# A change to a kernel

A Trainium2 kernel in Tile for eight cores. Each change is traced through the code before it is run; then its result is given, and at the end why.

## The inputs

From the reference program:

~~~python
D_MODEL = 2048
BATCH = 1
SEQ = 256
DEPTH = 1
N_MEM = 256
D_MIX = 2 * D_MODEL
D_SSD = D_MIX // 2
D_SC = D_MIX - D_SSD
SSD_HEADDIM = 64
SSD_HEADS = D_SSD // SSD_HEADDIM
SSD_GROUPS = 4
SSD_STATE = 128
SSD_CONV = 4
SSD_CHUNK = 256
D_XBC = D_SSD + 2 * SSD_GROUPS * SSD_STATE
DT_MIN = 1e-3
DT_MAX = 1e-1
SC_CONV = 3
SC_GROUPS = 16
XA_HEADS = 4
XA_HEADDIM = 128
D_XA = XA_HEADS * XA_HEADDIM
D_FF = ((8 * D_MODEL + 3 * 256 - 1) // (3 * 256)) * 256
NORM_EPS = 1e-5
D_IN_PROJ = D_SSD + D_XBC + SSD_HEADS + 3 * D_SC
IN_SPLITS = [D_SSD,
             D_SSD + D_XBC,
             D_SSD + D_XBC + SSD_HEADS,
             D_SSD + D_XBC + SSD_HEADS + D_SC,
             D_SSD + D_XBC + SSD_HEADS + 2 * D_SC]
kernel_name = "hybrid_ssd_shortconv_memxattn_trunk"
~~~

## The kernel

This version passes the check below.

~~~python
from contextlib import ExitStack
import concourse.bass as bass
from concourse import mybir
bf = mybir.dt.bfloat16
f32 = mybir.dt.float32
h16 = mybir.dt.float16
u16 = mybir.dt.uint16
AF = mybir.ActivationFunctionType
OP = mybir.AluOpType
X = mybir.AxisListType.X
ET = mybir.EngineType
G8 = [list(range(8))]
EPS = 1e-5
def input_shard_spec():
    c = ("core_a", "core_b", "hbm")
    h = ("core_a", "core_b")
    return {
        "w_out": (None, None, c),
        "w_q": (None, c, None),
        "w_k": (None, None, h),
        "w_v": (None, None, h),
        "w_o": (None, None, c),
        "w_gate": (None, None, c),
        "w_up": (None, None, c),
        "w_down": (None, None, c),
        "sc_conv_w": (None, None, c),
        "sc_norm": (None, c),
        "ssd_norm": (None, c),
        "norm_xa": (None, c),
        "norm_ffn": (None, c),
        "norm_final": (c,),
        "dt_bias": (None, c),
        "a_log": (None, c),
        "d_skip": (None, c),
    }
def kernel(tc, ins, outs):
    nc = tc.nc
    out = outs[0]
    V, S, T, GP, SY = nc.vector, nc.scalar, nc.tensor, nc.gpsimd, nc.sync
    xd, wi = ins["x"], ins["w_in"]
    with ExitStack() as ctx:
        P = ctx.enter_context(tc.sbuf_pool(name="pers", bufs=1))
        W = ctx.enter_context(tc.sbuf_pool(name="work", bufs=2))
        PS = ctx.enter_context(tc.psum_pool(name="psum", bufs=1))
        ctx.enter_context(tc.manual_schedule(engines={ET.PE, ET.Activation, ET.SP}))
        def t(shape, dt, name, tag=None):
            return P.tile(shape, dt, name=name, tag=tag or name)
        def w(shape, dt, tag, bufs=2):
            return W.tile(shape, dt, name=tag, tag=tag, bufs=bufs)
        def fw(n=256):
            return W.tile([128, n], f32, name="f", tag="f", bufs=8)
        def ps(shape, dt=f32):
            return PS.tile(shape, dt, name="mm", tag="mm", bufs=5)
        def psA(shape, dt=f32):
            return PS.tile(shape, dt, name="aux", tag="aux", bufs=3)
        def after(dma, inst):
            tc.add_manual_dep(dma.ins, inst.ins.name, mybir.DependencyInfo(mybir.DependencyClass.Sync, mybir.DependencyReason.DATA), reason="dma order")
        kpn = lambda ap: ap.rearrange("(k p) n -> p k n", p=128)
        xT0 = t([128, 16, 256], bf, "xT0")
        SY.dma_start_transpose(out=xT0[:], in_=xd[0, :, :])
        pid = nc.sync.partition_id()
        grp, par = pid // 2, pid % 2
        pg = nc.gpsimd.partition_id()
        gg, pr = pg // 2, pg % 2
        pv = nc.vector.partition_id()
        A = ctx.enter_context(ExitStack())
        PA = A.enter_context(tc.sbuf_pool(name="win", bufs=1))
        def win(name, off, n):
            tl = PA.tile([128, 16, n], bf, name=name)
            SY.dma_start(out=tl[:], in_=kpn(wi[0, :, bass.ds(off, n)]))
            return tl
        w_dt = win("w_dt", 5120 + pid * 4, 4)
        w_bc = win("w_bc", 4096 + grp * 128 + par * 512, 128)
        w_x = win("w_x", 2048 + pid * 256, 256)
        w_z = win("w_z", pid * 256, 256)
        w_u = win("w_u", 5152 + pid * 256, 256)
        w_c = win("w_c", 5152 + 4096 + pid * 256, 256)
        w_b = win("w_b", 5152 + 2048 + pid * 256, 256)
        w_out = t([128, 32, 256], bf, "w_out")
        for i in range(2):
            SY.dma_start(out=w_out[:, 16 * i:16 * i + 16], in_=kpn(ins["w_out"][0, 2048 * i:2048 * i + 2048, :]))
        identf = t([128, 128], f32, "identf")
        GP.memset(identf[:], 1.0)
        GP.affine_select(out=identf[:], in_=identf[:], compare_op=OP.is_equal, fill=0.0, base=0,
                         pattern=[[-1, 128]], channel_multiplier=1)
        ident = t([128, 128], bf, "ident")
        V.tensor_copy(out=ident[:], in_=identf[:])
        idh = t([128, 128], h16, "idh")
        V.tensor_copy(out=idh[:], in_=identf[:])
        tri = t([128, 384], f32, "tri")
        GP.memset(tri[:], 1.0)
        GP.affine_select(out=tri[:, 0:256], in_=tri[:, 0:256], compare_op=OP.is_ge, fill=0.0, base=0,
                         pattern=[[1, 256]], channel_multiplier=-1)
        GP.affine_select(out=tri[:, 256:384], in_=tri[:, 256:384], compare_op=OP.is_ge, fill=0.0, base=0,
                         pattern=[[1, 128]], channel_multiplier=-1)
        trib = t([128, 256], bf, "trib")
        V.tensor_copy(out=trib[:], in_=tri[:, 0:256])
        ones_d = t([128, 128], bf, "ones_d")
        V.memset(ones_d[:], 1.0 / 2048)
        ones_g = t([128, 128], bf, "ones_g")
        V.memset(ones_g[:], 1.0 / 128)
        ones_c = t([128, 1], bf, "ones_c")
        V.memset(ones_c[:], 1.0)
        one_f = t([1, 1], f32, "one_f")
        V.memset(one_f[:], 1.0)
        eps = t([128, 1], f32, "eps")
        V.memset(eps[:], EPS)
        prow = t([128, 128], bf, "prow")
        V.memset(prow[:], 0.0)
        R_MIX, R_XA, R_FFN, R_SSD, R_SC, R_SCW, R_CW, R_CB = 0, 32, 34, 36, 38, 40, 46, 58
        r128 = lambda ap: ap.rearrange("(k p) -> k p", p=128)
        GP.dma_start(out=prow[R_MIX:R_MIX + 16], in_=r128(ins["norm_mix"][0, :]))
        dtb = t([128, 4], bf, "dtb")
        alog = t([128, 4], bf, "alog")
        GP.dma_start(out=dtb[:], in_=ins["dt_bias"][0, :].partition_broadcast(128))
        GP.dma_start(out=alog[:], in_=ins["a_log"][0, :].partition_broadcast(128))
        cw, cb = ins["ssd_conv_w"], ins["ssd_conv_b"]
        xo, bo = pg * 256, 2048 + gg * 128 + pr * 512
        GP.dma_start(out=prow[R_CW:R_CW + 4], in_=cw[0, :, bass.ds(xo, 128)])
        GP.dma_start(out=prow[R_CW + 4:R_CW + 8], in_=cw[0, :, bass.ds(xo + 128, 128)])
        GP.dma_start(out=prow[R_CW + 8:R_CW + 12], in_=cw[0, :, bass.ds(bo, 128)])
        GP.dma_start(out=prow[R_CB:R_CB + 2], in_=r128(cb[0, bass.ds(xo, 256)]))
        GP.dma_start(out=prow[R_CB + 2:R_CB + 3], in_=cb[0:1, bass.ds(bo, 128)])
        GP.dma_start(out=prow[R_SCW:R_SCW + 6], in_=ins["sc_conv_w"][0, :, :].rearrange("k (j p) -> (k j) p", p=128))
        for row, nm in ((R_SSD, "ssd_norm"), (R_SC, "sc_norm"), (R_XA, "norm_xa"), (R_FFN, "norm_ffn")):
            GP.dma_start(out=prow[row:row + 2], in_=r128(ins[nm][0, :]))
        dsk = t([128, 2], bf, "dsk")
        dv = ins["d_skip"][0, :].rearrange("(j b) -> b j", b=2)
        gmemb = t([128, 8, 2], bf, "gmemb")
        with nc.allow_non_contiguous_dma(reason="two-byte scalars"):
            GP.dma_start(out=dsk[0:64], in_=dv[0].partition_broadcast(64))
            GP.dma_start(out=dsk[64:128], in_=dv[1].partition_broadcast(64))
            GP.dma_start(out=gmemb[:], in_=ins["mem_norm"][:].rearrange("(c p j) -> p c j", p=128, j=2))
        x_own = t([128, 2, 256], bf, "x_own")
        GP.dma_start(out=x_own[:], in_=xd[0, :, bass.ds(pg * 256, 256)].rearrange("(h p) n -> p h n", p=128))
        gfin = t([128, 256], bf, "gfin")
        GP.dma_start(out=gfin[:], in_=ins["norm_final"][:].partition_broadcast(128))
        pp = psA([128, 128], bf)
        T.transpose(pp[:], prow[:], ident[:])
        prm = t([128, 128], f32, "prm")
        V.tensor_copy(out=prm[:], in_=pp[:])
        dskf = t([128, 2], f32, "dskf")
        V.tensor_copy(out=dskf[:], in_=dsk[:])
        gmem = t([128, 8, 2], f32, "gmem")
        V.tensor_copy(out=gmem[:], in_=gmemb[:])
        col = lambda r: prm[:, r:r + 1]
        ball = t([128, 8, 256], h16, "ball")
        yall = t([128, 8, 516], bf, "yall")
        sall = [t([128, 8, 256], h16, f"sall{j}") for j in range(2)]
        qrc = t([128, 8, 130], h16, "qrc")
        oall = t([128, 8, 128], h16, "oall")
        h2all = t([128, 8, 516], h16, "h2all")
        cc = ctx.enter_context(ExitStack())
        c1 = cc.enter_context(tc.collective(replica_groups=G8, sems=7, shared_outs=[ball[:], yall[:], sall[0][:], sall[1][:], qrc[:], oall[:], h2all[:]]))
        def exch(c, i, dst, src, **kw):
            inc = c.remote_dma_broadcast_einops(dst.bitcast(u16), src.bitcast(u16), remote_sem=c.sems[i], **kw)
            c.wait_inc(c.sems[i], inc, acquire=[dst])
        AG = dict(repeat="R p f -> S p R f")
        def rms_rows(dst, src_ps, scale=1.0):
            lt = fw()
            S.activation(out=lt[:], in_=src_ps, func=AF.Ln, bias=eps[:, 0:1], scale=scale)
            S.activation(out=dst, in_=lt[:], func=AF.Exp, scale=-0.5)
        def rms_cols(dst, src, scale):
            lt = w([128, 8], f32, "lnc")
            n = dst.shape
            o = lt[:, 0:n[1]] if len(n) == 2 else lt[:].rearrange("p (a b) -> p a b", a=n[1])
            S.activation(out=o, in_=src, func=AF.Ln, bias=eps[:, 0:1], scale=scale)
            S.activation(out=dst, in_=o, func=AF.Exp, scale=-0.5)
        S.preload_act_table_set("natural_log_exp_and_others")
        acc = psA([128, 256])
        for k4 in range(8):
            sq = w([128, 2, 256], bf, "sq", 3)
            if k4 % 2 == 0:
                V.tensor_tensor(out=sq[:], in0=xT0[:, 2 * k4:2 * k4 + 2], in1=xT0[:, 2 * k4:2 * k4 + 2], op=OP.mult)
            else:
                S.activation(out=sq[:], in_=xT0[:, 2 * k4:2 * k4 + 2], func=AF.Square)
            for k in range(2):
                T.matmul(acc[:], lhsT=ones_d[:], rhs=sq[:, k], start=(k4 == 0 and k == 0), stop=(k4 == 7 and k == 1))
        xT = xT0[:].bitcast(h16)
        for k in range(16):
            V.tensor_scalar(out=xT[:, k], in0=xT0[:, k], scalar1=col(R_MIX + k), scalar2=None, op0=OP.mult)
        r1 = t([128, 256], f32, "r1bc")
        rms_rows(r1[:], acc[:])
        r1c = t([128, 2], f32, "r1c")
        rcp = psA([128, 2])
        dps = psA([128, 2, 4])
        for h in range(2):
            for k in range(16):
                T.matmul(dps[:, h], lhsT=xT[:, k, 128 * h:128 * h + 128], rhs=w_dt[:, k], start=(k == 0), stop=(k == 15))
        for h in range(2):
            T.matmul(rcp[:, h:h + 1], lhsT=r1[0:1, 128 * h:128 * h + 128], rhs=one_f[:], start=True, stop=True)
        V.tensor_copy(out=r1c[:], in_=rcp[:])
        def proj(wt, n0, n=128):
            p_ = ps([128, 256])
            for k in range(16):
                T.matmul(p_[:], lhsT=wt[:, k, n0:n0 + n], rhs=xT[:, k], start=(k == 0), stop=(k == 15))
            return p_
        def conv(p_, wrow):
            pre = w([128, 260], h16, "pre", 3)
            V.memset(pre[:, 0:4], 0.0)
            V.tensor_tensor(out=pre[:, 4:260], in0=p_[:], in1=r1[:], op=OP.mult)
            a = fw()
            V.tensor_scalar(out=a[:], in0=pre[:, 4:260], scalar1=col(wrow + 3), scalar2=None, op0=OP.mult)
            for k in range(3):
                V.scalar_tensor_tensor(out=a[:], in0=pre[:, 1 + k:257 + k], scalar=col(wrow + k), in1=a[:], op0=OP.mult, op1=OP.add)
            return a
        bcp = proj(w_bc, 0)
        dv_ = t([128, 2, 4], f32, "dv")
        for h in range(2):
            V.scalar_tensor_tensor(out=dv_[:, h], in0=dps[:, h], scalar=r1c[:, h:h + 1], in1=dtb[:], op0=OP.mult, op1=OP.add)
        da = t([128, 2, 4], f32, "da")
        S.activation(out=da[:], in_=dv_[:], func=AF.Abs)
        S.activation(out=da[:], in_=da[:], func=AF.Exp, scale=-1.0)
        S.activation(out=da[:], in_=da[:], func=AF.Ln, bias=1.0)
        ea = t([128, 4], f32, "ea")
        S.activation(out=ea[:], in_=alog[:], func=AF.Exp)
        dt_ = t([128, 2, 4], f32, "dt")
        V.scalar_tensor_tensor(out=dt_[:], in0=dv_[:], scalar=0.0, in1=da[:], op0=OP.max, op1=OP.add)
        adt = t([128, 2, 4], f32, "adt")
        for h in range(2):
            V.scalar_tensor_tensor(out=adt[:, h], in0=dt_[:, h], scalar=-1.0, in1=ea[:], op0=OP.mult, op1=OP.mult)
        ahl = t([128, 2, 2, 4], bf, "ahl")
        V.tensor_copy(out=ahl[:, 0], in_=adt[:])
        V.tensor_tensor(out=ahl[:, 1], in0=adt[:], in1=ahl[:, 0], op=OP.subtract)
        bca = conv(bcp, R_CW + 8)
        xp0 = proj(w_x, 0)
        acp = psA([128, 2, 4])
        for sb, n0, hh in ((0, 0, 0), (1, 128, 0), (1, 0, 1)):
            for l in range(2):
                T.matmul(acp[:, sb], lhsT=trib[:, n0:n0 + 128], rhs=ahl[:, l, hh], start=(l == 0 and n0 == 128 or sb == 0 and l == 0), stop=(l == 1 and (sb == 0 or hh == 1)))
        acol = t([128, 2, 4], f32, "acol")
        V.tensor_copy(out=acol[:], in_=acp[:])
        E = []
        for h in range(4):
            ap_ = psA([128, 256])
            for l in range(2):
                T.matmul(ap_[:], lhsT=ahl[:, l, 0, h:h + 1].to_broadcast([128, 128]), rhs=trib[:], start=(l == 0), stop=False)
            for l in range(2):
                T.matmul(ap_[:, 128:256], lhsT=ahl[:, l, 1, h:h + 1].to_broadcast([128, 128]), rhs=trib[:, 0:128], start=False, stop=(l == 1))
            d = w([128, 384], f32, "dec")
            V.tensor_scalar(out=d[:, 0:256], in0=ap_[:], scalar1=acol[:, 0, h:h + 1], scalar2=0.0, op0=OP.subtract, op1=OP.min)
            V.tensor_scalar(out=d[:, 256:384], in0=ap_[:, 128:256], scalar1=acol[:, 1, h:h + 1], scalar2=0.0, op0=OP.subtract, op1=OP.min)
            e = t([128, 384], bf, f"E{h}")
            S.activation(out=e[:], in_=d[:], func=AF.Exp)
            E.append(e)
        S.preload_act_table_set("silu_and_others")
        bsnd = t([128, 256], h16, "bsnd")
        S.activation(out=bsnd[:], in_=bca[:], func=AF.Silu, bias=col(R_CB + 2))
        exch(c1, 0, ball[:], bsnd[:], **AG)
        xc = t([128, 2, 256], h16, "xc")
        xa0 = conv(xp0, R_CW)
        xp1 = proj(w_x, 128)
        S.activation(out=xc[:, 0], in_=xa0[:], func=AF.Silu, bias=col(R_CB))
        xa1 = conv(xp1, R_CW + 4)
        zp0 = proj(w_z, 0)
        S.activation(out=xc[:, 1], in_=xa1[:], func=AF.Silu, bias=col(R_CB + 1))
        zp1 = proj(w_z, 128)
        zs = []
        for zp in (zp0, zp1):
            z_ = fw()
            V.tensor_tensor(out=z_[:], in0=zp[:], in1=r1[:], op=OP.mult)
            S.activation(out=z_[:], in_=z_[:], func=AF.Silu)
            zs.append(z_)
        S.preload_act_table_set("natural_log_exp_and_others")
        BC = t([128, 2, 256], h16, "BC")
        V.tensor_copy(out=BC[:], in_=ball[:, bass.ds(pv // 2 * 2, 2), :])
        xps = psA([128, 2, 256], h16)
        for sb in range(2):
            for j in range(2):
                T.transpose(xps[:, sb, 128 * j:128 * j + 128], xc[:, j, 128 * sb:128 * sb + 128], idh[:])
        xdt = t([128, 2, 256], bf, "xdt")
        for sb in range(2):
            V.tensor_tensor(out=xdt[:, sb].rearrange("p (h d) -> p h d", h=4), in0=xps[:, sb].rearrange("p (h d) -> p h d", h=4),
                            in1=dt_[:, sb].unsqueeze(2).to_broadcast([128, 4, 64]), op=OP.mult)
        cbp = psA([128, 384])
        T.matmul(cbp[:, 0:256], lhsT=BC[:, 0, 0:128], rhs=BC[:, 1], start=True, stop=True)
        T.matmul(cbp[:, 256:384], lhsT=BC[:, 0, 128:256], rhs=BC[:, 1, 128:256], start=True, stop=True)
        CBm = t([128, 384], bf, "CBm")
        V.tensor_tensor(out=CBm[:], in0=cbp[:], in1=tri[:], op=OP.mult)
        for h in range(4):
            V.tensor_tensor(out=E[h][:], in0=E[h][:], in1=CBm[:], op=OP.mult)
        up0 = proj(w_u, 0)
        y2 = t([128, 2, 256], f32, "y2")
        for j in range(2):
            yp = psA([128, 256])
            for b in range(2):
                h = 2 * j + b
                o = yp[64 * b:64 * b + 64]
                T.matmul(o[:, 0:256], lhsT=xdt[:, 0, 64 * h:64 * h + 64], rhs=E[h][:, 0:256], start=True, stop=False)
                T.matmul(o[:, 128:256], lhsT=xdt[:, 1, 64 * h:64 * h + 64], rhs=E[h][:, 256:384], start=False, stop=True)
            V.scalar_tensor_tensor(out=y2[:, j], in0=xc[:, j], scalar=dskf[:, j:j + 1], in1=yp[:], op0=OP.mult, op1=OP.add)
        ysnd = t([128, 516], bf, "ysnd")
        ysq = t([128, 2, 256], bf, "ysq")
        for j in range(2):
            V.tensor_tensor(out=y2[:, j], in0=y2[:, j], in1=zs[j][:], op=OP.mult)
            S.activation(out=ysq[:, j], in_=y2[:, j], func=AF.Square)
            V.tensor_scalar(out=ysnd[:, 256 * j:256 * j + 256], in0=y2[:, j], scalar1=col(R_SSD + j), scalar2=None, op0=OP.mult)
        cp0 = proj(w_c, 0)
        ysp = psA([128, 2])
        for h in range(2):
            for j in range(2):
                T.matmul(ysp[:, h:h + 1], lhsT=ysq[:, j, 128 * h:128 * h + 128], rhs=ones_c[:], start=(j == 0), stop=(j == 1))
        ydone = V.tensor_copy(out=ysnd[:, 512:516].bitcast(f32), in_=ysp[:])
        exch(c1, 1, yall[:], ysnd[:], **AG)
        up1 = proj(w_u, 128)
        cp1 = proj(w_c, 128)
        def short(up_, cp_, j):
            us, cs, pre, a = fw(), fw(), fw(258), w([128, 256], f32, "cu")
            V.tensor_tensor(out=us[:], in0=up_[:], in1=r1[:], op=OP.mult)
            V.tensor_tensor(out=cs[:], in0=cp_[:], in1=r1[:], op=OP.mult)
            V.memset(pre[:, 0:2], 0.0)
            V.tensor_tensor(out=pre[:, 2:258], in0=us[:], in1=cs[:], op=OP.mult)
            V.tensor_scalar(out=a[:], in0=pre[:, 2:258], scalar1=col(R_SCW + 4 + j), scalar2=None, op0=OP.mult)
            for k in range(2):
                V.scalar_tensor_tensor(out=a[:], in0=pre[:, k:256 + k], scalar=col(R_SCW + 2 * k + j), in1=a[:], op0=OP.mult, op1=OP.add)
            V.tensor_tensor(out=a[:], in0=a[:], in1=r1[:], op=OP.mult)
            return a
        cu = [short(up0, cp0, 0), short(up1, cp1, 1)]
        ssnd = [t([128, 256], h16, f"ssnd{j}") for j in range(2)]
        bps = [proj(w_b, 0)]
        rg = t([128, 4, 2], f32, "rg")
        h1 = t([128, 2, 256], f32, "h1")
        def s_tail(j, bp):
            v = fw()
            V.tensor_tensor(out=v[:], in0=bp[:], in1=cu[j][:], op=OP.mult)
            vq = w([128, 256], bf, "svq")
            S.activation(out=vq[:], in_=v[:], func=AF.Square)
            return v, vq
        def s_send(j, v, vq):
            sp = psA([128, 256])
            T.matmul(sp[:], lhsT=ones_g[:], rhs=vq[:], start=True, stop=True)
            rs = fw()
            rms_rows(rs[:], sp[:])
            i = V.scalar_tensor_tensor(out=ssnd[j][:], in0=v[:], scalar=col(R_SC + j), in1=rs[:], op0=OP.mult, op1=OP.mult)
            exch(c1, 2 + j, sall[j][:], ssnd[j][:], **AG)
            return i
        st0 = s_tail(0, bps[0])
        bps.append(proj(w_b, 128))
        s_send(0, *st0)
        st1 = s_tail(1, bps[1])
        A.close()
        PB = ctx.enter_context(tc.sbuf_pool(name="ffn", bufs=1, reuse_waits="tile"))
        memr = t([128, 2, 2048], bf, "memr")
        for h in range(2):
            after(SY.dma_start(out=memr[:, h], in_=ins["mem"][0, 128 * h:128 * h + 128, :]), ydone)
        wkv = t([128, 2, 16, 128], bf, "wkv")
        cpj = lambda ap: ap.rearrange("(c p j) n -> p c j n", p=128, j=2)
        after(SY.dma_start(out=wkv[:, 0].rearrange("p (c j) n -> p c j n", j=2), in_=cpj(ins["w_k"][0, :, :])), ydone)
        gs = t([128, 4, 2], f32, "gs")
        yst = yall[:, :, 512:516].bitcast(f32)
        V.tensor_tensor(out=gs[:], in0=yst[:, 0::2, :], in1=yst[:, 1::2, :], op=OP.add)
        rms_cols(rg[:], gs[:], 1.0 / 512)
        def out_ssd(h):
            prev = x_own[:, h]
            for g in range(4):
                p_ = ps([128, 256])
                i = 0
                for r in (2 * g, 2 * g + 1):
                    for j in range(2):
                        T.matmul(p_[:], lhsT=yall[:, r, 256 * j + 128 * h:256 * j + 128 * h + 128], rhs=w_out[:, 2 * r + j], start=(i == 0), stop=(i == 3))
                        i += 1
                V.scalar_tensor_tensor(out=h1[:, h], in0=p_[:], scalar=rg[:, g, h:h + 1], in1=prev, op0=OP.mult, op1=OP.add)
                prev = h1[:, h]
        out_ssd(0)
        sdone = s_send(1, *st1)
        after(SY.dma_start(out=wkv[:, 1].rearrange("p (c j) n -> p c j n", j=2), in_=cpj(ins["w_v"][0, :, :])), sdone)
        wq = t([128, 2, 512], bf, "wq")
        after(SY.dma_start(out=wq[:], in_=kpn(ins["w_q"][0, :, :])), sdone)
        wo = t([128, 4, 256], bf, "wo")
        after(SY.dma_start(out=wo[:], in_=kpn(ins["w_o"][0, :, :])), sdone)
        out_ssd(1)
        mst = t([128, 2], f32, "mst")
        rm = t([128, 2], f32, "rm")
        memn = memr[:].bitcast(h16)
        for h in range(2):
            junk = w([128, 2048], bf, "junk", 1)
            S.activation(out=junk[:], in_=memr[:, h], func=AF.Square, accum_out=mst[:, h:h + 1])
        rms_cols(rm[:], mst[:], 1.0 / 2048)
        for h in range(2):
            V.tensor_scalar(out=memn[:, h], in0=memr[:, h], scalar1=rm[:, h:h + 1], scalar2=None, op0=OP.mult)
        mT = t([128, 16, 256], h16, "mT")
        def mem_T(c):
            tp = psA([128, 2, 256], h16)
            for j in range(2):
                for h in range(2):
                    T.transpose(tp[:, j, 128 * h:128 * h + 128], memn[:, h, 256 * c + j:256 * c + 256:2], idh[:])
            for j in range(2):
                if j == 0:
                    V.tensor_scalar(out=mT[:, 2 * c + j], in0=tp[:, j], scalar1=gmem[:, c, j:j + 1], scalar2=None, op0=OP.mult)
                else:
                    S.activation(out=mT[:, 2 * c + j], in_=tp[:, j], func=AF.Copy, scale=gmem[:, c, j:j + 1])
        def out_sc(h):
            p_ = ps([128, 256])
            i = 0
            for j in range(2):
                for r in range(8):
                    T.matmul(p_[:], lhsT=sall[j][:, r, 128 * h:128 * h + 128], rhs=w_out[:, 16 + 2 * r + j], start=(i == 0), stop=(i == 15))
                    i += 1
            V.tensor_tensor(out=h1[:, h], in0=h1[:, h], in1=p_[:], op=OP.add)
        def rows_T(hrow, gain_row, snd, st, hb, h):
            S.activation(out=w([128, 256], bf, "junk2")[:], in_=hrow[:, h], func=AF.Square, accum_out=st[:, h:h + 1])
            V.tensor_copy(out=hb[:, h], in_=hrow[:, h])
            tp = psA([128, 2, 128], h16)
            for j in range(2):
                T.transpose(tp[:, j], hb[:, h, 128 * j:128 * j + 128], idh[:])
            for j in range(2):
                V.tensor_scalar(out=snd[:, 256 * j + 128 * h:256 * j + 128 * h + 128], in0=tp[:, j], scalar1=col(gain_row + j), scalar2=None, op0=OP.mult)
        h1T = t([128, 512], h16, "h1T")
        h1st = t([128, 2], f32, "h1st")
        h1b = t([128, 2, 256], h16, "h1b")
        out_sc(0)
        out_sc(1)
        rows_T(h1, R_XA, h1T, h1st, h1b, 0)
        rows_T(h1, R_XA, h1T, h1st, h1b, 1)
        qsnd = t([128, 8, 130], h16, "qsnd")
        for hd in range(4):
            qp = ps([128, 256])
            for j in range(2):
                T.matmul(qp[:], lhsT=wq[:, j, 128 * hd:128 * hd + 128], rhs=h1T[:, 256 * j:256 * j + 256], start=(j == 0), stop=(j == 1))
            dst = qsnd[:, 2 * hd:2 * hd + 2, 0:128]
            if hd % 2:
                S.activation(out=dst, in_=qp[:].rearrange("p (a b) -> p a b", a=2), func=AF.Copy)
            else:
                V.tensor_copy(out=dst, in_=qp[:].rearrange("p (a b) -> p a b", a=2))
        qdone = V.tensor_copy(out=qsnd[:, :, 128:130].bitcast(f32).rearrange("p (h t) o -> p h (t o)", t=2),
                              in_=h1st[:].unsqueeze(1).to_broadcast([128, 4, 2]))
        exch(c1, 4, qrc[:], qsnd[:], rearrange="R p S f -> S p R f")
        wgu = PB.tile([128, 16, 1408], bf, name="wgu")
        gv = [ins["w_gate"][0, :, :], ins["w_up"][0, :, :]]
        for m in range(2):
            after(SY.dma_start(out=wgu[:, :, 768 * m:768 * m + 256], in_=kpn(gv[m][:, 0:256])), qdone)
        for c in range(8):
            mem_T(c)
        kp = ps([128, 256])
        for k in range(16):
            T.matmul(kp[:], lhsT=wkv[:, 0, k], rhs=mT[:, k], start=(k == 0), stop=(k == 15))
        KT = t([128, 256], h16, "KT")
        V.tensor_copy(out=KT[:], in_=kp[:])
        Vm = t([128, 2, 128], h16, "Vm")
        for h in range(2):
            vp = ps([128, 128])
            for k in range(16):
                T.matmul(vp[:], lhsT=mT[:, k, 128 * h:128 * h + 128], rhs=wkv[:, 1, k], start=(k == 0), stop=(k == 15))
            S.copy(out=Vm[:, h], in_=vp[:])
        qs = ps([128, 128])
        for r in range(8):
            T.matmul(qs[:], lhsT=idh[:], rhs=qrc[:, r, 0:128], start=(r == 0), stop=(r == 7))
        qT = t([128, 128], h16, "qT")
        V.tensor_copy(out=qT[:], in_=qs[:])
        qtot = t([128, 1], f32, "qtot")
        V.tensor_reduce(out=qtot[:], in_=qrc[:, :, 128:130].bitcast(f32).rearrange("p r o -> p o r"), axis=X, op=OP.add)
        rq = t([128, 1], f32, "rq")
        rms_cols(rq[:], qtot[:], 1.0 / 2048)
        V.tensor_scalar(out=rq[:], in0=rq[:], scalar1=128.0 ** -0.5, scalar2=None, op0=OP.mult)
        sp = ps([128, 256])
        T.matmul(sp[:], lhsT=qT[:], rhs=KT[:], start=True, stop=True)
        mx = t([128, 1], f32, "mx")
        V.tensor_reduce(out=mx[:], in_=sp[:], axis=X, op=OP.max)
        nb = t([128, 1], f32, "nb")
        V.scalar_tensor_tensor(out=nb[:], in0=mx[:], scalar=-1.0, in1=rq[:], op0=OP.mult, op1=OP.mult)
        pe = t([128, 256], f32, "pe")
        sm = t([128, 1], f32, "sm")
        S.activation(out=pe[:], in_=sp[:], func=AF.Exp, scale=rq[:, 0:1], bias=nb[:, 0:1], accum_out=sm[:])
        V.reciprocal(out=sm[:], in_=sm[:])
        pb = t([128, 256], h16, "pb")
        V.tensor_scalar(out=pb[:], in0=pe[:], scalar1=sm[:, 0:1], scalar2=None, op0=OP.mult)
        ptp = psA([128, 2, 128], h16)
        for m in range(2):
            T.transpose(ptp[:, m], pb[:, 128 * m:128 * m + 128], idh[:])
        PT = t([128, 2, 128], h16, "PT")
        V.tensor_copy(out=PT[:], in_=ptp[:])
        op_ = ps([128, 128])
        for m in range(2):
            T.matmul(op_[:], lhsT=Vm[:, m], rhs=PT[:, m], start=(m == 0), stop=(m == 1))
        oT = t([128, 128], h16, "oT")
        V.tensor_copy(out=oT[:], in_=op_[:])
        exch(c1, 5, oall[:], oT[:], **AG)
        h2 = t([128, 2, 256], f32, "h2")
        h2T = t([128, 516], h16, "h2T")
        h2st = t([128, 2], f32, "h2st")
        h2b = t([128, 2, 256], h16, "h2b")
        for h in range(2):
            p_ = ps([128, 256])
            for k in range(4):
                T.matmul(p_[:], lhsT=oall[:, 2 * k + h], rhs=wo[:, k], start=(k == 0), stop=(k == 3))
            V.tensor_tensor(out=h2[:, h], in0=h1[:, h], in1=p_[:], op=OP.add)
        rows_T(h2, R_FFN, h2T, h2st, h2b, 0)
        rows_T(h2, R_FFN, h2T, h2st, h2b, 1)
        hdone = V.tensor_copy(out=h2T[:, 512:516].bitcast(f32), in_=h2st[:])
        exch(c1, 6, h2all[:], h2T[:], **AG)
        cc.close()
        after(SY.dma_start(out=wgu[:, :, 256:704], in_=kpn(gv[0][:, 256:704])), hdone)
        after(SY.dma_start(out=wgu[:, :, 1024:1408], in_=kpn(gv[1][:, 256:640])), hdone)
        after(SY.dma_start(out=wgu[:, :, 704:768], in_=kpn(gv[1][:, 640:704])), hdone)
        wd = [t([128, 8, 2, 256], bf, f"wd{i}", tg) for i, tg in enumerate(("memr", "mT", "wkv"))]
        wdv = ins["w_down"][0, :, :].rearrange("(r n) c -> r n c", r=8)
        hall01 = t([128, 2, 8, 512], bf, "hall01", "w_out")
        hall2 = t([128, 8, 512], bf, "hall2", "xT0")
        hall = [hall01[:, 0], hall01[:, 1], hall2[:]]
        fa = t([128, 2, 8, 258], bf, "fa", "yall")
        c2 = cc.enter_context(tc.collective(replica_groups=G8, sems=5, shared_outs=[hall01[:], hall2[:], fa[:]]))
        htot = t([128, 2], f32, "htot")
        V.tensor_reduce(out=htot[:], in_=h2all[:, :, 512:516].bitcast(f32).rearrange("p r h -> p h r"), axis=X, op=OP.add)
        bp_ = psA([128, 256])
        hid = [t([128, 512], bf, f"hid{i}") for i in range(3)]
        V.memset(hid[2][64:128, 256:512], 0.0)
        r2 = t([128, 256], f32, "r2")
        def gu(lhs, n=128):
            p_ = ps([128, 256])
            for k in range(16):
                r, j = k // 2, k % 2
                T.matmul(p_[:], lhsT=lhs(k), rhs=h2all[:, r, 256 * j:256 * j + 256], start=(k == 0), stop=(k == 15))
            return p_
        def act(gp, up, n, dst):
            ga, ua = fw(), fw()
            V.tensor_tensor(out=ga[:n], in0=gp, in1=r2[:n], op=OP.mult)
            S.activation(out=ga[:n], in_=ga[:n], func=AF.Silu)
            V.tensor_tensor(out=ua[:n], in0=up, in1=r2[128 - n:128], op=OP.mult)
            return V.tensor_tensor(out=dst, in0=ga[:n], in1=ua[:n], op=OP.mult)
        g0 = gu(lambda k: wgu[:, k, 0:128])
        for h in range(2):
            T.matmul(bp_[:, 128 * h:128 * h + 128], lhsT=htot[:, h:h + 1].to_broadcast([128, 128]), rhs=identf[:], start=True, stop=True)
        rms_rows(r2[:], bp_[:], 1.0 / 2048)
        S.preload_act_table_set("silu_and_others")
        g1 = gu(lambda k: wgu[:, k, 128:256])
        for b in range(6):
            dst = lambda n: hid[b // 2][:n, 256 * (b % 2):256 * (b % 2) + 256]
            if b == 5:
                p_ = gu(lambda k: wgu[:, k, 640:768])
                done = act(p_[0:64], p_[64:128], 64, dst(64))
            else:
                gp = (g0, g1)[b] if b < 2 else gu(lambda k: wgu[:, k, 128 * b:128 * b + 128])
                up = gu(lambda k: wgu[:, k, 768 + 128 * b:896 + 128 * b])
                done = act(gp[:], up[:], 128, dst(128))
            if b % 2:
                exch(c2, b // 2, hall[b // 2], hid[b // 2][:], **AG)
                if b == 1:
                    for i in range(5):
                        after(SY.dma_start(out=wd[i // 2][:, :, i % 2], in_=wdv[:, 128 * i:128 * i + 128].rearrange("r p c -> p r c")), done)
                    after(SY.dma_start(out=wd[2][0:64, :, 1], in_=wdv[:, 640:704].rearrange("r p c -> p r c")), done)
        S.preload_act_table_set("natural_log_exp_and_others")
        ob = t([128, 2, 2048], bf, "ob")
        dp = [ps([128, 256]), ps([128, 256])]
        for h in range(2):
            i = 0
            for b in range(6):
                n = 128 if b < 5 else 64
                for r in range(8):
                    T.matmul(dp[h][:], lhsT=hall[b // 2][:n, r, 256 * (b % 2) + 128 * h:256 * (b % 2) + 128 * h + 128], rhs=wd[b // 2][:n, r, b % 2], start=(i == 0), stop=(i == 47))
                    i += 1
            h3 = t([128, 256], f32, f"h3{h}")
            V.tensor_tensor(out=h3[:], in0=h2[:, h], in1=dp[h][:], op=OP.add)
            fs = t([128, 258], bf, f"fs{h}")
            st = t([128, 1], f32, f"fst{h}")
            S.activation(out=w([128, 256], bf, "junk2")[:], in_=h3[:], func=AF.Square, accum_out=st[:])
            V.tensor_tensor(out=fs[:, 0:256], in0=h3[:], in1=gfin[:], op=OP.mult)
            S.copy(out=fs[:, 256:258].bitcast(f32), in_=st[:])
            exch(c2, 3 + h, fa[:, h], fs[:], **AG)
        for h in range(2):
            ft = t([128, 1], f32, f"ft{h}")
            V.tensor_reduce(out=ft[:], in_=fa[:, h, :, 256:258].bitcast(f32).rearrange("p r h -> p h r"), axis=X, op=OP.add)
            rf = t([128, 1], f32, f"rf{h}")
            rms_cols(rf[:], ft[:], 1.0 / 2048)
            V.tensor_scalar(out=ob[:, h].rearrange("p (r c) -> p r c", r=8), in0=fa[:, h, :, 0:256], scalar1=rf[:, 0:1], scalar2=None, op0=OP.mult)
            SY.dma_start(out=out[0, 128 * h:128 * h + 128, :], in_=ob[:, h])
        cc.close()
~~~

## The check

Each version is built for the chip and then run in the instruction-level simulator with its race detector on. The run must end, and the outputs must be finite and agree with the reference within bounds. A version can fail by a data race, a semaphore race, a deadlock, NaN or inf, wrong values, a read of memory that it has not written, or a refusal by the build. The simulator fills memory that was never written with NaN and refuses most reads of bytes that still belong to an earlier tile. Tile gives a tile its slot at its first write; tiles of one tag take their slots in the order in which the code first writes them, while other ready work may be reordered; a deadlock over slots is found when the kernel is built.

## Change 1, to the kernel above

~~~diff
--- before.py
+++ after.py
@@ -42,7 +42,7 @@
         P = ctx.enter_context(tc.sbuf_pool(name="pers", bufs=1))
         W = ctx.enter_context(tc.sbuf_pool(name="work", bufs=2))
         PS = ctx.enter_context(tc.psum_pool(name="psum", bufs=1))
-        ctx.enter_context(tc.manual_schedule(engines={ET.PE, ET.Activation, ET.SP}))
+        ctx.enter_context(tc.manual_schedule(engines={ET.PE, ET.Activation, ET.SP, ET.Pool}))
         def t(shape, dt, name, tag=None):
             return P.tile(shape, dt, name=name, tag=tag or name)
         def w(shape, dt, tag, bufs=2):
@@ -57,32 +57,60 @@
             tc.add_manual_dep(dma.ins, inst.ins.name, mybir.DependencyInfo(mybir.DependencyClass.Sync, mybir.DependencyReason.DATA), reason="dma order")
         kpn = lambda ap: ap.rearrange("(k p) n -> p k n", p=128)
         xT0 = t([128, 16, 256], bf, "xT0")
-        SY.dma_start_transpose(out=xT0[:], in_=xd[0, :, :])
+        S.dma_start_transpose(out=xT0[:], in_=xd[0, :, :])
         pid = nc.sync.partition_id()
         grp, par = pid // 2, pid % 2
-        pg = nc.gpsimd.partition_id()
-        gg, pr = pg // 2, pg % 2
-        pv = nc.vector.partition_id()
         A = ctx.enter_context(ExitStack())
         PA = A.enter_context(tc.sbuf_pool(name="win", bufs=1))
         def win(name, off, n):
             tl = PA.tile([128, 16, n], bf, name=name)
-            SY.dma_start(out=tl[:], in_=kpn(wi[0, :, bass.ds(off, n)]))
-            return tl
-        w_dt = win("w_dt", 5120 + pid * 4, 4)
-        w_bc = win("w_bc", 4096 + grp * 128 + par * 512, 128)
-        w_x = win("w_x", 2048 + pid * 256, 256)
-        w_z = win("w_z", pid * 256, 256)
-        w_u = win("w_u", 5152 + pid * 256, 256)
-        w_c = win("w_c", 5152 + 4096 + pid * 256, 256)
-        w_b = win("w_b", 5152 + 2048 + pid * 256, 256)
-        w_out = t([128, 32, 256], bf, "w_out")
-        for i in range(2):
-            SY.dma_start(out=w_out[:, 16 * i:16 * i + 16], in_=kpn(ins["w_out"][0, 2048 * i:2048 * i + 2048, :]))
+            return tl, SY.dma_start(out=tl[:], in_=kpn(wi[0, :, bass.ds(off, n)]))
+        prow = t([128, 128], bf, "prow")
+        V.memset(prow[:], 0.0)
+        mrow = t([128, 128], bf, "mrow")
+        V.memset(mrow[:], 0.0)
+        grow = t([128, 256], bf, "grow")
+        V.memset(grow[:], 0.0)
+        R_XA, R_FFN, R_SSD, R_SC, R_SCW, R_CW, R_CB, R_D = 0, 2, 4, 6, 8, 16, 28, 32
+        r128 = lambda ap: ap.rearrange("(k p) -> k p", p=128)
+        GP.dma_start(out=mrow[0:16], in_=r128(ins["norm_mix"][0, :]))
         identf = t([128, 128], f32, "identf")
         GP.memset(identf[:], 1.0)
         GP.affine_select(out=identf[:], in_=identf[:], compare_op=OP.is_equal, fill=0.0, base=0,
                          pattern=[[-1, 128]], channel_multiplier=1)
+        pg = nc.gpsimd.partition_id()
+        gg, pr = pg // 2, pg % 2
+        cw, cb = ins["ssd_conv_w"], ins["ssd_conv_b"]
+        xo, bo = pg * 256, 2048 + gg * 128 + pr * 512
+        GP.dma_start(out=prow[R_CW + 8:R_CW + 12], in_=cw[0, :, bass.ds(bo, 128)])
+        GP.dma_start(out=prow[R_CB + 2:R_CB + 3], in_=cb[0:1, bass.ds(bo, 128)])
+        for j in range(2):
+            GP.dma_start(out=prow[R_CW + 4 * j:R_CW + 4 * j + 4], in_=cw[0, :, bass.ds(xo + 128 * j, 128)])
+        GP.dma_start(out=prow[R_CB:R_CB + 2], in_=r128(cb[0, bass.ds(xo, 256)]))
+        with nc.allow_non_contiguous_dma(reason="two-byte scalars"):
+            GP.dma_start(out=prow[R_D:R_D + 2].rearrange("j (b d) -> j b d", b=2),
+                         in_=ins["d_skip"][0, :].rearrange("(j b) -> j b", b=2).unsqueeze(2).to_broadcast([2, 2, 64]))
+        dtb = t([128, 4], bf, "dtb")
+        alog = t([128, 4], bf, "alog")
+        S.dma_start(out=dtb[:], in_=ins["dt_bias"][0, :].partition_broadcast(128))
+        S.dma_start(out=alog[:], in_=ins["a_log"][0, :].partition_broadcast(128))
+        for row, nm in ((R_SSD, "ssd_norm"), (R_SC, "sc_norm"), (R_XA, "norm_xa"), (R_FFN, "norm_ffn")):
+            GP.dma_start(out=prow[row:row + 2], in_=r128(ins[nm][0, :]))
+        GP.dma_start(out=prow[R_SCW:R_SCW + 6], in_=ins["sc_conv_w"][0, :, :].rearrange("k (j p) -> (k j) p", p=128))
+        GP.dma_start(out=grow[0:8], in_=ins["mem_norm"][:].rearrange("(c q) -> c q", q=256))
+        w_dt, _ = win("w_dt", 5120 + pid * 4, 4)
+        w_bc, _ = win("w_bc", 4096 + grp * 128 + par * 512, 128)
+        w_x, dx = win("w_x", 2048 + pid * 256, 256)
+        w_z, dz = win("w_z", pid * 256, 256)
+        w_u, du = win("w_u", 5152 + pid * 256, 256)
+        w_c, _ = win("w_c", 5152 + 4096 + pid * 256, 256)
+        w_b, _ = win("w_b", 5152 + 2048 + pid * 256, 256)
+        x_own = t([128, 2, 256], bf, "x_own")
+        SY.dma_start(out=x_own[:], in_=xd[0, :, bass.ds(pid * 256, 256)].rearrange("(h p) n -> p h n", p=128))
+        gfin = t([128, 256], bf, "gfin")
+        SY.dma_start(out=gfin[:], in_=ins["norm_final"][:].partition_broadcast(128))
+        w_out = t([128, 32, 256], bf, "w_out")
+        dwo = [SY.dma_start(out=w_out[:, 16 * i:16 * i + 16], in_=kpn(ins["w_out"][0, 2048 * i:2048 * i + 2048, :])) for i in range(2)]
         ident = t([128, 128], bf, "ident")
         V.tensor_copy(out=ident[:], in_=identf[:])
         idh = t([128, 128], h16, "idh")
@@ -105,45 +133,11 @@
         V.memset(one_f[:], 1.0)
         eps = t([128, 1], f32, "eps")
         V.memset(eps[:], EPS)
-        prow = t([128, 128], bf, "prow")
-        V.memset(prow[:], 0.0)
-        R_MIX, R_XA, R_FFN, R_SSD, R_SC, R_SCW, R_CW, R_CB = 0, 32, 34, 36, 38, 40, 46, 58
-        r128 = lambda ap: ap.rearrange("(k p) -> k p", p=128)
-        GP.dma_start(out=prow[R_MIX:R_MIX + 16], in_=r128(ins["norm_mix"][0, :]))
-        dtb = t([128, 4], bf, "dtb")
-        alog = t([128, 4], bf, "alog")
-        GP.dma_start(out=dtb[:], in_=ins["dt_bias"][0, :].partition_broadcast(128))
-        GP.dma_start(out=alog[:], in_=ins["a_log"][0, :].partition_broadcast(128))
-        cw, cb = ins["ssd_conv_w"], ins["ssd_conv_b"]
-        xo, bo = pg * 256, 2048 + gg * 128 + pr * 512
-        GP.dma_start(out=prow[R_CW:R_CW + 4], in_=cw[0, :, bass.ds(xo, 128)])
-        GP.dma_start(out=prow[R_CW + 4:R_CW + 8], in_=cw[0, :, bass.ds(xo + 128, 128)])
-        GP.dma_start(out=prow[R_CW + 8:R_CW + 12], in_=cw[0, :, bass.ds(bo, 128)])
-        GP.dma_start(out=prow[R_CB:R_CB + 2], in_=r128(cb[0, bass.ds(xo, 256)]))
-        GP.dma_start(out=prow[R_CB + 2:R_CB + 3], in_=cb[0:1, bass.ds(bo, 128)])
-        GP.dma_start(out=prow[R_SCW:R_SCW + 6], in_=ins["sc_conv_w"][0, :, :].rearrange("k (j p) -> (k j) p", p=128))
-        for row, nm in ((R_SSD, "ssd_norm"), (R_SC, "sc_norm"), (R_XA, "norm_xa"), (R_FFN, "norm_ffn")):
-            GP.dma_start(out=prow[row:row + 2], in_=r128(ins[nm][0, :]))
-        dsk = t([128, 2], bf, "dsk")
-        dv = ins["d_skip"][0, :].rearrange("(j b) -> b j", b=2)
-        gmemb = t([128, 8, 2], bf, "gmemb")
-        with nc.allow_non_contiguous_dma(reason="two-byte scalars"):
-            GP.dma_start(out=dsk[0:64], in_=dv[0].partition_broadcast(64))
-            GP.dma_start(out=dsk[64:128], in_=dv[1].partition_broadcast(64))
-            GP.dma_start(out=gmemb[:], in_=ins["mem_norm"][:].rearrange("(c p j) -> p c j", p=128, j=2))
-        x_own = t([128, 2, 256], bf, "x_own")
-        GP.dma_start(out=x_own[:], in_=xd[0, :, bass.ds(pg * 256, 256)].rearrange("(h p) n -> p h n", p=128))
-        gfin = t([128, 256], bf, "gfin")
-        GP.dma_start(out=gfin[:], in_=ins["norm_final"][:].partition_broadcast(128))
-        pp = psA([128, 128], bf)
-        T.transpose(pp[:], prow[:], ident[:])
-        prm = t([128, 128], f32, "prm")
-        V.tensor_copy(out=prm[:], in_=pp[:])
-        dskf = t([128, 2], f32, "dskf")
-        V.tensor_copy(out=dskf[:], in_=dsk[:])
-        gmem = t([128, 8, 2], f32, "gmem")
-        V.tensor_copy(out=gmem[:], in_=gmemb[:])
-        col = lambda r: prm[:, r:r + 1]
+        pv = nc.vector.partition_id()
+        mp = psA([128, 128], bf)
+        T.transpose(mp[:], mrow[:], ident[:])
+        mixc = t([128, 16], f32, "mixc")
+        V.tensor_copy(out=mixc[:], in_=mp[:, 0:16])
         ball = t([128, 8, 256], h16, "ball")
         yall = t([128, 8, 516], bf, "yall")
         sall = [t([128, 8, 256], h16, f"sall{j}") for j in range(2)]
@@ -170,15 +164,18 @@
         acc = psA([128, 256])
         for k4 in range(8):
             sq = w([128, 2, 256], bf, "sq", 3)
-            if k4 % 2 == 0:
-                V.tensor_tensor(out=sq[:], in0=xT0[:, 2 * k4:2 * k4 + 2], in1=xT0[:, 2 * k4:2 * k4 + 2], op=OP.mult)
+            if k4 % 4 == 0:
+                sqi = V.tensor_tensor(out=sq[:], in0=xT0[:, 2 * k4:2 * k4 + 2], in1=xT0[:, 2 * k4:2 * k4 + 2], op=OP.mult)
             else:
                 S.activation(out=sq[:], in_=xT0[:, 2 * k4:2 * k4 + 2], func=AF.Square)
             for k in range(2):
                 T.matmul(acc[:], lhsT=ones_d[:], rhs=sq[:, k], start=(k4 == 0 and k == 0), stop=(k4 == 7 and k == 1))
         xT = xT0[:].bitcast(h16)
         for k in range(16):
-            V.tensor_scalar(out=xT[:, k], in0=xT0[:, k], scalar1=col(R_MIX + k), scalar2=None, op0=OP.mult)
+            xgi = V.tensor_scalar(out=xT[:, k], in0=xT0[:, k], scalar1=mixc[:, k:k + 1], scalar2=None, op0=OP.mult)
+            if k == 0:
+                after(dx, xgi)
+        after(dz, xgi)
         r1 = t([128, 256], f32, "r1bc")
         rms_rows(r1[:], acc[:])
         r1c = t([128, 2], f32, "r1c")
@@ -195,16 +192,28 @@
             for k in range(16):
                 T.matmul(p_[:], lhsT=wt[:, k, n0:n0 + n], rhs=xT[:, k], start=(k == 0), stop=(k == 15))
             return p_
-        def conv(p_, wrow):
+        def conv(p_, wrow, st):
             pre = w([128, 260], h16, "pre", 3)
             V.memset(pre[:, 0:4], 0.0)
             V.tensor_tensor(out=pre[:, 4:260], in0=p_[:], in1=r1[:], op=OP.mult)
             a = fw()
-            V.tensor_scalar(out=a[:], in0=pre[:, 4:260], scalar1=col(wrow + 3), scalar2=None, op0=OP.mult)
+            S.activation(out=a[:], in_=pre[:, 4:260], func=AF.Copy, scale=col(wrow + 3 * st))
             for k in range(3):
-                V.scalar_tensor_tensor(out=a[:], in0=pre[:, 1 + k:257 + k], scalar=col(wrow + k), in1=a[:], op0=OP.mult, op1=OP.add)
+                V.scalar_tensor_tensor(out=a[:], in0=pre[:, 1 + k:257 + k], scalar=col(wrow + k * st), in1=a[:], op0=OP.mult, op1=OP.add)
             return a
         bcp = proj(w_bc, 0)
+        pp = psA([128, 128], bf)
+        T.transpose(pp[:], prow[:], ident[:])
+        prm = t([128, 128], f32, "prm")
+        V.tensor_copy(out=prm[:], in_=pp[:])
+        dskf = prm[:, R_D:R_D + 2]
+        gmp = psA([128, 2, 128], bf)
+        for j in range(2):
+            T.transpose(gmp[:, j], grow[:, j::2], ident[:])
+        gmem = t([128, 8, 2], f32, "gmem")
+        for j in range(2):
+            V.tensor_copy(out=gmem[:, :, j], in_=gmp[:, j, 0:8])
+        col = lambda r: prm[:, r:r + 1]
         dv_ = t([128, 2, 4], f32, "dv")
         for h in range(2):
             V.scalar_tensor_tensor(out=dv_[:, h], in0=dps[:, h], scalar=r1c[:, h:h + 1], in1=dtb[:], op0=OP.mult, op1=OP.add)
@@ -222,7 +231,16 @@
         ahl = t([128, 2, 2, 4], bf, "ahl")
         V.tensor_copy(out=ahl[:, 0], in_=adt[:])
         V.tensor_tensor(out=ahl[:, 1], in0=adt[:], in1=ahl[:, 0], op=OP.subtract)
-        bca = conv(bcp, R_CW + 8)
+        bca = conv(bcp, R_CW + 8, 1)
+        bsnd = t([128, 256], h16, "bsnd")
+        bsg, bv = fw(), fw()
+        S.activation(out=bv[:], in_=bca[:], func=AF.Identity, bias=col(R_CB + 2))
+        S.activation(out=bsg[:], in_=bv[:], func=AF.Exp, scale=-1.0)
+        S.activation(out=bsg[:], in_=bsg[:], func=AF.Ln, bias=1.0)
+        S.activation(out=bsg[:], in_=bsg[:], func=AF.Exp, scale=-1.0)
+        bdone = V.tensor_tensor(out=bsnd[:], in0=bv[:], in1=bsg[:], op=OP.mult)
+        after(du, bdone)
+        exch(c1, 0, ball[:], bsnd[:], **AG)
         xp0 = proj(w_x, 0)
         acp = psA([128, 2, 4])
         for sb, n0, hh in ((0, 0, 0), (1, 128, 0), (1, 0, 1)):
@@ -244,14 +262,11 @@
             S.activation(out=e[:], in_=d[:], func=AF.Exp)
             E.append(e)
         S.preload_act_table_set("silu_and_others")
-        bsnd = t([128, 256], h16, "bsnd")
-        S.activation(out=bsnd[:], in_=bca[:], func=AF.Silu, bias=col(R_CB + 2))
-        exch(c1, 0, ball[:], bsnd[:], **AG)
         xc = t([128, 2, 256], h16, "xc")
-        xa0 = conv(xp0, R_CW)
+        xa0 = conv(xp0, R_CW, 1)
         xp1 = proj(w_x, 128)
         S.activation(out=xc[:, 0], in_=xa0[:], func=AF.Silu, bias=col(R_CB))
-        xa1 = conv(xp1, R_CW + 4)
+        xa1 = conv(xp1, R_CW + 4, 1)
         zp0 = proj(w_z, 0)
         S.activation(out=xc[:, 1], in_=xa1[:], func=AF.Silu, bias=col(R_CB + 1))
         zp1 = proj(w_z, 128)
@@ -301,6 +316,7 @@
             for j in range(2):
                 T.matmul(ysp[:, h:h + 1], lhsT=ysq[:, j, 128 * h:128 * h + 128], rhs=ones_c[:], start=(j == 0), stop=(j == 1))
         ydone = V.tensor_copy(out=ysnd[:, 512:516].bitcast(f32), in_=ysp[:])
+        after(dwo[1], ydone)
         exch(c1, 1, yall[:], ysnd[:], **AG)
         up1 = proj(w_u, 128)
         cp1 = proj(w_c, 128)
@@ -404,7 +420,8 @@
             for j in range(2):
                 T.transpose(tp[:, j], hb[:, h, 128 * j:128 * j + 128], idh[:])
             for j in range(2):
-                V.tensor_scalar(out=snd[:, 256 * j + 128 * h:256 * j + 128 * h + 128], in0=tp[:, j], scalar1=col(gain_row + j), scalar2=None, op0=OP.mult)
+                i = V.tensor_scalar(out=snd[:, 256 * j + 128 * h:256 * j + 128 * h + 128], in0=tp[:, j], scalar1=col(gain_row + j), scalar2=None, op0=OP.mult)
+            return i
         h1T = t([128, 512], h16, "h1T")
         h1st = t([128, 2], f32, "h1st")
         h1b = t([128, 2, 256], h16, "h1b")
@@ -425,10 +442,15 @@
         qdone = V.tensor_copy(out=qsnd[:, :, 128:130].bitcast(f32).rearrange("p (h t) o -> p h (t o)", t=2),
                               in_=h1st[:].unsqueeze(1).to_broadcast([128, 4, 2]))
         exch(c1, 4, qrc[:], qsnd[:], rearrange="R p S f -> S p R f")
-        wgu = PB.tile([128, 16, 1408], bf, name="wgu")
-        gv = [ins["w_gate"][0, :, :], ins["w_up"][0, :, :]]
-        for m in range(2):
-            after(SY.dma_start(out=wgu[:, :, 768 * m:768 * m + 256], in_=kpn(gv[m][:, 0:256])), qdone)
+        wg0 = PB.tile([128, 16, 256], bf, name="wg0")
+        wu0 = PB.tile([128, 16, 256], bf, name="wu0")
+        wg1 = PB.tile([128, 16, 512], bf, name="wg1")
+        wu1 = PB.tile([128, 16, 384], bf, name="wu1")
+        wgt, wup = ins["w_gate"][0, :, :], ins["w_up"][0, :, :]
+        gcol = lambda b: (wg0, 128 * b) if b < 2 else (wg1, 128 * b - 256)
+        ucol = lambda b: (wu0, 128 * b) if b < 2 else (wu1, 128 * b - 256)
+        after(SY.dma_start(out=wg0[:], in_=kpn(wgt[:, 0:256])), qdone)
+        SY.dma_start(out=wu0[:], in_=kpn(wup[:, 0:256]))
         for c in range(8):
             mem_T(c)
         kp = ps([128, 256])
@@ -485,13 +507,13 @@
                 T.matmul(p_[:], lhsT=oall[:, 2 * k + h], rhs=wo[:, k], start=(k == 0), stop=(k == 3))
             V.tensor_tensor(out=h2[:, h], in0=h1[:, h], in1=p_[:], op=OP.add)
         rows_T(h2, R_FFN, h2T, h2st, h2b, 0)
-        rows_T(h2, R_FFN, h2T, h2st, h2b, 1)
-        hdone = V.tensor_copy(out=h2T[:, 512:516].bitcast(f32), in_=h2st[:])
+        hdone = rows_T(h2, R_FFN, h2T, h2st, h2b, 1)
+        V.tensor_copy(out=h2T[:, 512:516].bitcast(f32), in_=h2st[:])
         exch(c1, 6, h2all[:], h2T[:], **AG)
         cc.close()
-        after(SY.dma_start(out=wgu[:, :, 256:704], in_=kpn(gv[0][:, 256:704])), hdone)
-        after(SY.dma_start(out=wgu[:, :, 1024:1408], in_=kpn(gv[1][:, 256:640])), hdone)
-        after(SY.dma_start(out=wgu[:, :, 704:768], in_=kpn(gv[1][:, 640:704])), hdone)
+        after(SY.dma_start(out=wg1[:, :, 0:448], in_=kpn(wgt[:, 256:704])), hdone)
+        SY.dma_start(out=wu1[:], in_=kpn(wup[:, 256:640]))
+        SY.dma_start(out=wg1[:, :, 448:512], in_=kpn(wup[:, 640:704]))
         wd = [t([128, 8, 2, 256], bf, f"wd{i}", tg) for i, tg in enumerate(("memr", "mT", "wkv"))]
         wdv = ins["w_down"][0, :, :].rearrange("(r n) c -> r n c", r=8)
         hall01 = t([128, 2, 8, 512], bf, "hall01", "w_out")
@@ -505,11 +527,11 @@
         hid = [t([128, 512], bf, f"hid{i}") for i in range(3)]
         V.memset(hid[2][64:128, 256:512], 0.0)
         r2 = t([128, 256], f32, "r2")
-        def gu(lhs, n=128):
+        def gu(tl, n0):
             p_ = ps([128, 256])
             for k in range(16):
                 r, j = k // 2, k % 2
-                T.matmul(p_[:], lhsT=lhs(k), rhs=h2all[:, r, 256 * j:256 * j + 256], start=(k == 0), stop=(k == 15))
+                T.matmul(p_[:], lhsT=tl[:, k, n0:n0 + 128], rhs=h2all[:, r, 256 * j:256 * j + 256], start=(k == 0), stop=(k == 15))
             return p_
         def act(gp, up, n, dst):
             ga, ua = fw(), fw()
@@ -517,20 +539,20 @@
             S.activation(out=ga[:n], in_=ga[:n], func=AF.Silu)
             V.tensor_tensor(out=ua[:n], in0=up, in1=r2[128 - n:128], op=OP.mult)
             return V.tensor_tensor(out=dst, in0=ga[:n], in1=ua[:n], op=OP.mult)
-        g0 = gu(lambda k: wgu[:, k, 0:128])
+        g0 = gu(*gcol(0))
         for h in range(2):
             T.matmul(bp_[:, 128 * h:128 * h + 128], lhsT=htot[:, h:h + 1].to_broadcast([128, 128]), rhs=identf[:], start=True, stop=True)
         rms_rows(r2[:], bp_[:], 1.0 / 2048)
         S.preload_act_table_set("silu_and_others")
-        g1 = gu(lambda k: wgu[:, k, 128:256])
+        g1 = gu(*gcol(1))
         for b in range(6):
             dst = lambda n: hid[b // 2][:n, 256 * (b % 2):256 * (b % 2) + 256]
             if b == 5:
-                p_ = gu(lambda k: wgu[:, k, 640:768])
+                p_ = gu(*gcol(5))
                 done = act(p_[0:64], p_[64:128], 64, dst(64))
             else:
-                gp = (g0, g1)[b] if b < 2 else gu(lambda k: wgu[:, k, 128 * b:128 * b + 128])
-                up = gu(lambda k: wgu[:, k, 768 + 128 * b:896 + 128 * b])
+                gp = (g0, g1)[b] if b < 2 else gu(*gcol(b))
+                up = gu(*ucol(b))
                 done = act(gp[:], up[:], 128, dst(128))
             if b % 2:
                 exch(c2, b // 2, hall[b // 2], hid[b // 2][:], **AG)
~~~

### Trace

1. The diff, in order.
   - `manual_schedule` gains `ET.Pool`.
   - The transposing load of `xT0` moves from SP to ScalarE.
   - `win` returns (tile, DMA), and the loads are re-ordered.
   - `prow` gets a new row map; new `mrow`, `grow`, `mixc`; `d_skip` goes into prow rows 32-33; `dsk`, `gmemb` go.
   - `dtb`, `alog` load from ScalarE; `x_own`, `gfin` from SP.
   - `pp` moves behind `bcp`; `mp` and `gmp` are new in tag `aux`.
   - Squares split 2/6 between VectorE and ScalarE.
   - `after` now ties `dx`, `dz`, `du`, `dwo[1]` to instructions written later.
   - `conv` takes a stride, and its first tap is a ScalarE Copy.
   - `bsnd` is built from Exp/Ln, and exchange 0 moves earlier.
   - `wgu` splits into `wg0`, `wu0`, `wg1`, `wu1`; `rows_T` returns its last write; `gu` takes a tile and a column.

2. Row map. R_XA 0-1, R_FFN 2-3, R_SSD 4-5, R_SC 6-7, R_SCW 8-13, R_CW 16-27, R_CB 28-30, R_D 32-33: no overlap. `cw[0, :, ds]` gives 4 tap rows, so taps of x half j sit at 16+4j..19+4j and B/C taps at 24-27. `col(wrow + 3 * st)` with st=1 reads row wrow+3, and the loop reads wrow..wrow+2. Calls use 24, 16 and 20, each matching its load.

3. `d_skip`. Destination rows 32+j are split (b=2, d=64) from source `(j b)` with a repeated last dim. After the transpose, `prm[p, 32+j]` is d_skip[2j + p//64]. The old code put `dv[0][j]` = d_skip[2j] in partitions 0-63 and d_skip[2j+1] above. Equal. Only the source repeats elements; the destination names each once.

4. `mem_norm`. `grow[c, q]` holds element 256c+q. The transpose of `grow[:, j::2]` gives `gmp[p, j, c]` = element 256c+2p+j, and columns 0:8 go to `gmem[:, :, j]`. The old pattern `(c p j) -> p c j` names the same element. Rows 8-127 are zeroed by the memset, so no unwritten bytes enter the transpose. `mrow` is zeroed too; column k of `mp` is norm_mix chunk k, 16 columns into `mixc`.

5. Names before use. `conv` closes over `col`, assigned after `bcp = proj(w_bc, 0)` but before `bca = conv(...)`. Input scaling now uses `mixc`. No later line names `gv`, `wgu`, `dsk` or `gmemb`. `dskf` is a slice of `prm`, sliced again by j.

6. Could a load tied to a later instruction close a cycle? SP order: w_dt, w_bc, w_x (waits for xgi k=0), w_z (waits for k=15), w_u (waits for `bdone`), w_c, w_b, x_own, gfin, w_out half 0, half 1 (waits for `ydone`).
   - xgi k=0 needs xT0 (ScalarE queue), the square of chunks 0-1 and `mixc`, which needs `mrow` and `ident`. None is behind w_x on SP.
   - k=15 needs the last Square. That needs `sq` slots freed by matmuls using `ones_d`, with no weight load among them.
   - `bdone` needs w_bc, r1, `prm` and the ScalarE chain. PE order there is acc, dps (w_dt), rcp, bcp (w_bc), pp: all ahead of xp0.
   - `ydone` needs w_x, w_z, w_u and w_c (`cp0` precedes `ysp`), all ahead of half 1. `y2` reads nothing from w_out.
   No cycle.

7. ScalarE in order: transpose DMA, two small DMAs, Squares, the r1 pair, Abs/Exp/Ln, Exp of alog, the Copy tap of bca, Identity, Exp, Ln, Exp, then the four E exps. The Copy tap needs `prm`, whose transpose is behind bcp on PE, and bcp does not need it. Later, the Copy for xa1 waits for xp1 after `xc[:, 0]`; xp1 does not need that Silu. Closed.

8. Tag `aux`, 3 slots. First writes: mp, acc, dps, rcp, pp, gmp, acp. rcp needs a slot from mp (read by `mixc`); pp needs acc (read by the first Ln) or another. gmp takes what `r1c` or the `dv_` pair frees; `dv_` needs only r1c, dps and dtb. acp follows once a copy is done. Apart from the `dv_` pair, which needs `r1c` and so rcp, and rcp can take mp's slot, no reader that frees a slot waits for a later `aux` tile.

9. Tag `f`, 8 slots. lt, a, bv, bsg, xa0, xa1, z0, z1 fill them. `bsg` is created before `bv` but written after it, and slots follow first writes. us of the first `short` needs lt's slot, free after the r1 Exp. zs are consumed by the y2 products before `short`. Closed.

10. Early exchange 0. Could the Pool order stall the sends? Its printed order is the `mrow` DMA, identf, the prow DMAs, grow, tri, then exchanges 0 to 6 and the second collective's. tri is ready before the first consumer, and every exchange keeps its index and source order on all cores. The inside of `exch`'s builder calls is left out. The second collective's tags (w_out, xT0, yall) have their last readers in earlier code, independent of its own sends.

11. The new activation. exp(-ln(1+exp(-v))) is sigmoid(v), and `bv * bsg` is silu. Overflow would need v below about -88, which normalised projections do not approach. The Trainium skill's ScalarE page counts identity and copy as fillers in every set, and exp with ln share the preloaded set. The pointer scale on the Copy and the pointer bias on the Identity are legal operands.

12. Transpose queue. The Trainium skill's DMA page allows the transpose on SP or ACT alike. There is still one transpose stream, and SP's plain loads beside it need nothing. In-place scaling of xT0 still has tracked Square reads before it.

13. FFN weights. wg1 columns 0:448 are gate 256:704, and 448:512 are up 640:704. gcol(5) starts at 384: 64 gate then 64 up columns, as `p_[0:64]`, `p_[64:128]` expect. gcol(4) reads 256:384 = gate 512:640; ucol(4) reads wu1 256:384 = up 512:640. gcol(0), gcol(1) read wg0. The bytes are 8192+8192+16384+12288 = 45056, the old 16·1408·2. `wu0`, `wu1` lost their manual edge, but slot-reuse and reader edges are tracked by tile, and the edge only timed the load.

14. Space. mrow 256, grow 512, mixc 64 less dsk, gmemb and dskf: under 1 KiB more. A rough total of persistent 135 KB, work 24 KB and win 45 KB leaves several KB under 208 KiB.

15. Weighing. No step found a fault certain or possible on the printed lines. The riskiest new access is the w_x load waiting for an instruction written after it; step 6 closes it, since `xgi` at k=0 needs only xT0, its square and `mixc`. The residual risk is how the builder takes such a forward edge and the ordered Pool queue. The forecast is a pass.

Verdict before the run: it passes the check (chance of passing: 77 in 100).

### Result

The version passed the check.

## Why change 1 passed

A near version read memory that it had not written, or went out of bounds:

~~~text
concourse.bass_interp.WorkerFailure: Worker process crashed during simulation: 1 (exit code 1), 2 (exit code 1), 3 (exit code 1), 4 (exit code 1), 5 (exit code 1), 6 (exit code 1), 7 (exit code 1), 8 (exit code 1)
Worker 1 raised ValueError: prow_112: access pattern [[256, 4], [1, 256]] at element offset 2048, with 2-byte elements, spans bytes [0, 512) of each partition, counted from the tensor's first byte there, but the tensor's bytes there are [0, 256). On trn2 a run past the end does not wrap into the next partition: it lands on whatever is allocated after the tensor in the same one. Keep the access inside the tensor, or allocate one tensor that covers the whole range
[cut]
~~~

From that version to this one (the hunks that bear on the fault; 3 others are left out):

~~~diff
--- before.py
+++ after.py
@@ -74,7 +74,9 @@
         R_XA, R_FFN, R_SSD, R_SC, R_SCW, R_CW, R_CB, R_D = 0, 2, 4, 6, 8, 16, 28, 32
         r128 = lambda ap: ap.rearrange("(k p) -> k p", p=128)
-        kj = lambda ap: ap.rearrange("k (j p) -> k j p", p=128)
-        kd = lambda ap: ap.rearrange("(k j) p -> k j p", j=2)
         GP.dma_start(out=mrow[0:16], in_=r128(ins["norm_mix"][0, :]))
+        identf = t([128, 128], f32, "identf")
+        GP.memset(identf[:], 1.0)
+        GP.affine_select(out=identf[:], in_=identf[:], compare_op=OP.is_equal, fill=0.0, base=0,
+                         pattern=[[-1, 128]], channel_multiplier=1)
         pg = nc.gpsimd.partition_id()
         gg, pr = pg // 2, pg % 2
@@ -83,5 +85,6 @@
         GP.dma_start(out=prow[R_CW + 8:R_CW + 12], in_=cw[0, :, bass.ds(bo, 128)])
         GP.dma_start(out=prow[R_CB + 2:R_CB + 3], in_=cb[0:1, bass.ds(bo, 128)])
-        GP.dma_start(out=kd(prow[R_CW:R_CW + 8]), in_=kj(cw[0, :, bass.ds(xo, 256)]))
+        for j in range(2):
+            GP.dma_start(out=prow[R_CW + 4 * j:R_CW + 4 * j + 4], in_=cw[0, :, bass.ds(xo + 128 * j, 128)])
         GP.dma_start(out=prow[R_CB:R_CB + 2], in_=r128(cb[0, bass.ds(xo, 256)]))
         with nc.allow_non_contiguous_dma(reason="two-byte scalars"):
@@ -94,5 +97,5 @@
         for row, nm in ((R_SSD, "ssd_norm"), (R_SC, "sc_norm"), (R_XA, "norm_xa"), (R_FFN, "norm_ffn")):
             GP.dma_start(out=prow[row:row + 2], in_=r128(ins[nm][0, :]))
-        GP.dma_start(out=kd(prow[R_SCW:R_SCW + 6]), in_=kj(ins["sc_conv_w"][0, :, :]))
+        GP.dma_start(out=prow[R_SCW:R_SCW + 6], in_=ins["sc_conv_w"][0, :, :].rearrange("k (j p) -> (k j) p", p=128))
         GP.dma_start(out=grow[0:8], in_=ins["mem_norm"][:].rearrange("(c q) -> c q", q=256))
         w_dt, _ = win("w_dt", 5120 + pid * 4, 4)
@@ -255,13 +263,9 @@
             E.append(e)
         S.preload_act_table_set("silu_and_others")
-        bsnd = t([128, 256], h16, "bsnd")
-        bdone = S.activation(out=bsnd[:], in_=bca[:], func=AF.Silu, bias=col(R_CB + 2))
-        after(du, bdone)
-        exch(c1, 0, ball[:], bsnd[:], **AG)
         xc = t([128, 2, 256], h16, "xc")
-        xa0 = conv(xp0, R_CW, 2)
+        xa0 = conv(xp0, R_CW, 1)
         xp1 = proj(w_x, 128)
         S.activation(out=xc[:, 0], in_=xa0[:], func=AF.Silu, bias=col(R_CB))
-        xa1 = conv(xp1, R_CW + 1, 2)
+        xa1 = conv(xp1, R_CW + 4, 1)
         zp0 = proj(w_z, 0)
         S.activation(out=xc[:, 1], in_=xa1[:], func=AF.Silu, bias=col(R_CB + 1))
~~~

It holds because every load into `prow` walks partitions in its leading dim only. The place where this could most easily have broken is the tap loads, and the near version broke there. Its `kd` view split rows as "(k j) p -> k j p", so `j` stepped a whole row of 128 elements, which is another partition, in a later dim.

The message prints the result as [[256, 4], [1, 256]] at element offset 2048. That offset is 16·128, so it points to row `R_CW` = 16 and to the eight-row tap load. The run of 256 elements is 512 bytes, while `prow` holds 256 bytes per partition. The message states the rule itself: such a run does not wrap into the next partition. The DMA page says the same.

The passing version loads each half with `prow[R_CW + 4 * j:R_CW + 4 * j + 4]`: four leading rows of 128 elements, taken from `bass.ds(xo + 128 * j, 128)`. The calls change with it. `conv(xp1, R_CW + 4, 1)` reads rows 20 to 23, where the near version interleaved the halves at stride 2.

The `sc_conv_w` load had the same fault in the near version, though the message does not reach it. Its reshaping now sits on the DRAM source. The `d_skip` destination "j (b d) -> j b d" splits only within a row: 2·64 = 128 elements.

On a chip. No chip run of this version is shown, and a pass in the simulator leaves that open.

The trace in hindsight. The forecast was right. 

Step 2 decided the tap loads: rows 16+4j to 19+4j, matched to calls at 24, 16 and 20. It checked which row holds which tap, but did not test whether a destination steps partitions in a later dim, and that is what broke the near version. Step 3 came nearest, working out the `d_skip` split element by element.

The result settles, for the simulator, the forward edges of step 6 and the ordered Pool queue. Step 10 left the inside of the exchange calls open. Step 11 guessed the range of the projections, step 13 what the builder tracks once the edges on `wu0` and `wu1` go, and step 14 used rough totals; the pass contradicts none of these.

To carry over. When small loads into a tile's rows are merged or regrouped, write out the SBUF-side pattern and check that only dim 0 steps partitions and that the later dims stay within one row's bytes. Then check that readers use the same row order.
